# A change to a kernel

A Trainium2 kernel in raw Bass. Each change is traced through the code before it is run; then its result is given, and at the end why.

## The inputs

From the reference program:

~~~python
D_MODEL = 1024
BATCH = 1
SEQ = 1024
DEPTH = 2
CTX_LEN = 256
GRID_W = 64
F32 = jnp.float32
GLA_HEADS = 4
GLA_DK = 64
GLA_DV = 64
GLA_GATE_RANK = 16
GLA_GATE_NORM = 16.0
GLA_CHUNK = 64
DIFF_HEADS = 4
DIFF_DH = 32
DIFF_DV = 2 * DIFF_DH
SWA_HEADS = 8
SWA_KV_HEADS = 2
SWA_Q_PER_KV = SWA_HEADS // SWA_KV_HEADS
SWA_DH = 64
WINDOW = 128
BLOCK = 128
ROPE_BASE = 10000.0
GLA_QK_W = GLA_HEADS * GLA_DK
GLA_V_W = GLA_HEADS * GLA_DV
DIFF_QK_W = DIFF_HEADS * 2 * DIFF_DH
DIFF_V_W = DIFF_HEADS * DIFF_DV
SWA_Q_W = SWA_HEADS * SWA_DH
SWA_KV_W = SWA_KV_HEADS * SWA_DH
IN_SPLITS = (GLA_QK_W, GLA_QK_W, GLA_V_W, GLA_V_W, GLA_GATE_RANK, GLA_GATE_RANK,
             DIFF_QK_W, DIFF_QK_W, DIFF_V_W, SWA_Q_W, SWA_KV_W, SWA_KV_W)
IN_WIDTH = 2 * GLA_QK_W + 2 * GLA_V_W + 2 * GLA_GATE_RANK + 2 * DIFF_QK_W + DIFF_V_W + SWA_Q_W + 2 * SWA_KV_W
MIX_WIDTH = GLA_V_W + DIFF_V_W + SWA_Q_W
FFN_HIDDEN = ((8 * D_MODEL // 3 + 255) // 256) * 256
def setup_inputs(seed: int = 0) -> dict:
    key = jax.random.key(seed)
    ks = jax.random.split(key, 20)
    D = D_MODEL
    def nrm(k, shape, s):
        return jax.random.normal(k, shape, F32) * s
    return {
        'x': nrm(ks[0], (BATCH, SEQ, D), 1.0),
        'c': nrm(ks[1], (BATCH, D), 1.0),
        'ctx': nrm(ks[2], (BATCH, CTX_LEN, D), 1.0),
        'c_ctx': nrm(ks[3], (D,), 1.0),
        'w_ada': nrm(ks[4], (DEPTH, D, 6 * D), 0.5 * D ** -0.5),
        'b_ada': nrm(ks[5], (DEPTH, 6 * D), 0.02),
        'w_in': nrm(ks[6], (DEPTH, D, IN_WIDTH), D ** -0.5),
        'w_gla_gate': nrm(ks[7], (DEPTH, 2, GLA_GATE_RANK, GLA_QK_W), GLA_GATE_RANK ** -0.5),
        'b_gla_gate': nrm(ks[8], (DEPTH, 2, GLA_QK_W), 0.1),
        'gla_norm_g': 1.0 + nrm(ks[9], (DEPTH, GLA_DV), 0.02),
        'diff_lambda': nrm(ks[10], (DEPTH, 4, DIFF_DH), 0.1),
        'diff_norm_g': 1.0 + nrm(ks[11], (DEPTH, DIFF_DV), 0.02),
        'swa_sink': nrm(ks[12], (DEPTH, SWA_HEADS), 0.5),
        'w_out': nrm(ks[13], (DEPTH, MIX_WIDTH, D), MIX_WIDTH ** -0.5 * DN_BETA),
        'ln_g': 1.0 + nrm(ks[14], (DEPTH, 2, D), 0.02),
        'ln_b': nrm(ks[15], (DEPTH, 2, D), 0.02),
        'w_ffn_gate': nrm(ks[16], (DEPTH, D, FFN_HIDDEN), D ** -0.5),
        'w_ffn_up': nrm(ks[17], (DEPTH, D, FFN_HIDDEN), D ** -0.5),
        'w_ffn_down': nrm(ks[18], (DEPTH, FFN_HIDDEN, D), FFN_HIDDEN ** -0.5 * DN_BETA),
    }
def setup_inputs(seed=0):
    import zlib
    import numpy as np
    out = dict(_drawn_inputs(seed))
    spreads = {}
    factors = {'ctx': 5.035,
     'b_ada': 4.993,
     'w_gla_gate': 7.588,
     'b_gla_gate': 8.0,
     'gla_norm_g': 51.24,
     'diff_lambda': 8.0,
     'diff_norm_g': 44.266,
     'swa_sink': 200.0}
    for name, (base, spread) in spreads.items():
        noise = np.random.default_rng([zlib.crc32(name.encode()), seed]).standard_normal(out[name].shape)
        drawn = base * np.exp(spread * noise) if base else spread * noise
        out[name] = __import__('jax').numpy.asarray(drawn.astype(out[name].dtype))
    for name, factor in factors.items():
        out[name] = (out[name] * factor).astype(out[name].dtype)
    return out
~~~

## The kernel

This version passes the check below. Parts that the changes do not touch are left out, as marked.

~~~python
import math
from contextlib import ExitStack
import concourse.bass as bass
import concourse.mybir as mybir
F32 = mybir.dt.float32
F32R = mybir.dt.float32r
I32 = mybir.dt.int32
ALU = mybir.AluOpType
ACT = mybir.ActivationFunctionType
AX = mybir.AxisListType
P = 128
LAYERS = 2
D = 1024
KT = D // P
N_CTX, N_LAT = 256, 1024
T = N_CTX + N_LAT
CTX_TILES, LAT_TILES = N_CTX // P, N_LAT // P
TILES = CTX_TILES + LAT_TILES
BANK = 512
# ... lines 20 to 23 left out
FFN_GROUPS = FFN_TILES // 2
LATE_TILES = list(range(TILES - 4, TILES))
# ... lines 26 to 29 left out
IN_TILES = 15
# ... lines 31 to 41 left out
NCH = T // CH
LEVELS = [64, 32, 16, 8, 4, 2, 1]
DIFF_HEADS, DIFF_DH = 4, 32
EARLY_HEADS = 3
SWA_HEADS, SWA_Q_PER_KV, SWA_DH = 8, 4, 64
SWA_KEYS = N_CTX + 3 * P
Q_RING = 4
EPS = 1e-6
ALPHA = (2.0 * LAYERS) ** 0.25
def peeled(eng, first, end, body):
    body(first, True)
    if end - first > 1:
        with eng.Fori(first + 1, end) as i:
            body(i, False)
def wait_apart(eng, sem, value, passed):
    eng.wait_ge(sem, value)
    eng.sem_inc(passed, 1)
def wait_count(eng, sem, value):
    if not isinstance(value, int) or value > 0:
        eng.wait_ge(sem, value)
class Live:
    def __init__(self, r, units, before):
        self.r, self.units, self.before = r, units, before
# ... lines 65 to 71 stand in the diff
            step(i, r, Live(r, units, (i - first) * units))
    if end > first + inline:
# ... lines 74 to 81 stand in the diff
    def ps(name, shape):
        return ctx.enter_context(nc.psum_tensor(name, shape, F32))
    def sem(name):
        return nc.alloc_semaphore(phase + name)
    return sb, ps, sem
def product(pe, out, st_hi, st_lo, mv_hi, mv_lo, start, stop):
    pe.matmul(out, st_hi, mv_hi, start=start, stop=False)
# ... lines 89 to 91 left out
    sb, _, sem = allocators(nc, ctx, f"in_w{layer}_")
    nm = f"in_w{layer}_"
# ... lines 94 to 101 left out
    sb, _, sem = allocators(nc, ctx, f"ring{layer}_")
# ... lines 103 to 109 left out
def first_norm(nc, t, res):
    with nc.cleanup_on_exit(), ExitStack() as ctx:
        sb, ps, sem = allocators(nc, ctx, "first_")
        uhi, ulo, ident, silu_c, weights = res["uhi"], res["ulo"], res["ident"], res["silu_c"], res["in_weights"]
        MOD_CHUNKS = 4
        WR = 3
        TURNS = 3
        GROUPS = [range(0, 4), range(4, 8), range(8, TILES)]
        units = [(g, kp) for g in range(len(GROUPS)) for kp in range(KT // 2)]
# ... lines 119 to 121 left out
        W = sb("first_ada_w", [P, WR, KT, BANK])
        B = sb("first_ada_b", [P, MOD_CHUNKS, P])
        R = sb("first_rows", [P, MOD_CHUNKS, P])
        mods = sb("first_mods", [P, MOD_CHUNKS, 4, 2])
        h = sb("first_h", [P, TILES, D])
        stats = sb("first_stats", [P, TILES, 2, 6])
        mv = sb("first_mv", [P, TILES, 2])
        sd = sb("first_sd", [P, TILES])
        rstd = sb("first_rstd", [P, TILES])
        nmu = sb("first_nmu", [P, TILES])
        eps = sb("first_eps", [P, 1])
        TR = ps("first_tr", [P, TURNS, 2, BANK])
# ... lines 134 to 137 left out
        h_in = [sem(f"h_in{i}") for i in range(TILES)]
        product_done, row_done, rows_turned, mods_done = sem("product_done"), sem("row_done"), sem("rows_turned"), sem("mods_done")
        st_done, mv_done, sd_done, rs_done, nm_done = sem("st_done"), sem("mv_done"), sem("sd_done"), sem("rs_done"), sem("nm_done")
        normed, turned, u_done, hi_done, lo_pool, lo_dve = (
            sem("normed"), sem("turned"), sem("u_done"), sem("hi_done"), sem("lo_pool"), sem("lo_dve"))
# ... lines 143 to 147 left out
        def columns(u):
            tiles = GROUPS[units[u][0]]
            return slice(tiles[0] * P, (tiles[-1] + 1) * P)
        def parts(u):
            return slice(2 * units[u][1], 2 * units[u][1] + 2)
        def modulated(u):
            first = 2 * (u % 4)
            return W[:, 1 + u // 4 % 2, first:first + 2, 0:len(GROUPS[units[u][0]]) * P]
        def factor(which, k, stream):
            return mods[:, 2 * which + k // 4, k % 4, 1 - stream:2 - stream]
        @block.sync
        def _(sp):
            def load_tile(i):
                src = t["ctx"][i * P:(i + 1) * P, :] if i < CTX_TILES else t["x"][(i - CTX_TILES) * P:(i - CTX_TILES + 1) * P, :]
                sp.dma_start(h[:, i, :], src).then_inc(h_in[i], 16)
            def load_chunk(c):
# ... lines 164 to 166 left out
                for j in range(4):
                    part = slice(c * BANK + j * P, c * BANK + (j + 1) * P)
# ... lines 169 to 197 left out
        def _(pe):
# ... lines 199 to 211 left out
            def turn(u):
                g, kp = units[u]
                pe.wait_ge(normed, GROUPS[g][-1] + 1)
                if u >= TURNS:
                    pe.wait_ge(u_done, u - TURNS + 1)
                for kk in range(2):
                    for a, i in enumerate(GROUPS[g]):
                        mm = pe.transpose(TR[:, u % TURNS, kk, a * P:(a + 1) * P], h[:, i, (2 * kp + kk) * P:(2 * kp + kk + 1) * P], ident[:, :])
                mm.then_inc(turned, 1)
# ... lines 221 to 295 left out
def norm_tiles(nc, t, res, kind, layer, tiles, last):
    with nc.cleanup_on_exit(), ExitStack() as ctx:
        sb, ps, sem = allocators(nc, ctx, f"norm_{kind}{layer}_")
        nm = f"norm_{kind}{layer}_"
# ... lines 300 to 306 left out
        first_pair, end_pair = tiles[0] // 2, tiles[-1] // 2 + 1
# ... lines 308 to 311 left out
        uhi, ulo, ident = res["uhi"], res["ulo"], res["ident"]
# ... lines 313 to 330 left out
        TR = ps(nm + "tr", [P, 2, KT, P])
# ... lines 332 to 349 left out
        st_done, mv_done, sd_done, rs_done, nm_done, normed = (
            [sem(n + str(j)) for j in range(2)] for n in ("st_done", "mv_done", "sd_done", "rs_done", "nm_done", "normed"))
        centered, h_done = sem("centered"), sem("h_done")
        turned, u_done, u_hi, u_lo = sem("turned"), sem("u_done"), sem("u_hi"), sem("u_lo")
# ... lines 354 to 382 left out
        def stagger(eng, step):
            back = SPLIT if modulated else NEXT
            staggered(eng, first_pair, end_pair, 2, back, step, inline=end_pair - first_pair)
# ... lines 386 to 493 left out
            def inverse(i, u, j):
                s = u % 2
                dve.wait_ge(sd_done[j], count(i, u))
                dve.reciprocal(rstd[:, s, j:j + 1], sd[:, s, j:j + 1]).then_inc(rs_done[j], 1)
                dve.wait_ge(rs_done[j], count(i, u))
# ... lines 499 to 605 left out
            def step(i, r, live):
                if attn and live(0) and not first_tile(i, r):
                    s = r % 2
                    pool.wait_ge(mix_hi, count(i, r))
                    pool.tensor_tensor(mlo[:, s, :, :], mix[:, :, :], mhi[:, s, :, :].bitcast(F32), ALU.subtract).then_inc(mix_lo, 1)
                if modulated and live(SPLIT) and not late(i, r - SPLIT):
                    u, s = r - SPLIT, (r - SPLIT) % 2
                    at = bass.ds(i * 2 * P + u * P, P)
                    pool.wait_ge(u_hi, count(i, u))
                    pool.tensor_tensor(ulo[:, :, at], x[:, s, :].rearrange("p (k n) -> p k n", k=KT), uhi[:, :, at].bitcast(F32), ALU.subtract).then_inc(u_lo, 1)
# ... lines 616 to 621 left out
        sb, ps, sem = allocators(nc, ctx, f"in{layer}_")
        nm = f"in{layer}_"
        uhi, ulo, ident = res["uhi"], res["ulo"], res["ident"]
# ... lines 625 to 663 left out
        units = [0, 1, "A", "B"] + list(range(2, IN_TILES))
        LAST = IN_TILES - 1
# ... lines 666 to 979 left out
    nm = f"outproj{layer}_"
# ... lines 981 to 1000 left out
    nm = f"head{layer}_"
# ... lines 1002 to 1012 left out
    for part, dst in enumerate((ghi, glo)):
        sp.dma_start(dst.bitcast(F32), t["gates"][part, :, h, :, :]).then_inc(done, 16)
def load_keys_and_queries(sp, t, h, kq, done):
    for rows, a, b in ((slice(0, 64), T_GK, T_GQ), (slice(64, P), T_GQ, T_GK)):
# ... lines 1017 to 1024 left out
    sb, _, sem = allocators(nc, ctx, f"early{layer}_")
    nm = f"early{layer}_"
# ... lines 1027 to 1040 left out
    rows = slice(HEAD_DK + 64 * h, HEAD_DK + 64 * h + 64)
    for j, part in enumerate((0, 1, 0)):
        sp.dma_start(dst[32 * j:32 * j + 32, :, :].bitcast(F32), t["heads"][part, rows, 0:T].rearrange("(a p) n -> p a n", p=32)).then_inc(done, 16)
def load_differential_queries(sp, t, dst, column, done):
    for j, part in enumerate((0, 0, 1)):
# ... lines 1046 to 1049 left out
        sb, ps, sem = allocators(nc, ctx, f"gla{layer}_")
        nm = f"gla{layer}_"
        ident = res["ident"]
        H, STEPS, RING = 4, 5, 3
# ... lines 1054 to 1058 left out
        NA, t0 = NCH - C0, C0 * P
        head = res["head"][layer]
        square = head["lv"]
# ... lines 1062 to 1065 left out
        E = sb(nm + "E", [P, 2, 2, T])
# ... lines 1067 to 1071 left out
        V = sb(nm + "V", [P, NCH, 2 * P])
        KT_ = sb(nm + "KeT", [P, NCH, P])
        S = sb(nm + "S", [P, 2, NCH, HALF])
# ... lines 1075 to 1080 left out
        block_mean = sb(nm + "block_mean", [P, P])
        eps = sb(nm + "eps", [P, 1])
        sd = sb(nm + "sd", [P, 2, 2 * NCH])
        rs = sb(nm + "rs", [P, 2, 2 * NCH])
# ... lines 1085 to 1121 left out
        for name, engine in ((("output", H - 1), "act"), (("mean", 1), "act"), (("root", 1), "dve")):
            plan(name, engine, 1)
        at = {name: n for n, name in enumerate(order)}
# ... lines 1125 to 1314 left out
            def mean(i):
                s = slot(("mean", i))
                pe.wait_ge(squared, i + 1)
                pe.wait_ge(load["bm"], 16)
                for c in ASKED:
                    mm = pe.matmul(U[:, s, 2 * c:2 * c + 2], square[:, chunk(c)], block_mean[:, 0:P:HALF], start=True, stop=True)
                mm.then_inc(unit_done, 1)
            def root(i):
                s = slot(("root", i))
                pe.wait_ge(rs_done, i + 1)
                for c in ASKED:
                    for half, rows in enumerate((UP, DOWN)):
                        spread = rs[:, i, 2 * c + half:2 * c + half + 1].to_broadcast([P, HALF])
                        mm = pe.matmul(U[rows, s, chunk(c)], spread, ident[:, :], start=True, stop=True)
                mm.then_inc(unit_done, 1)
# ... lines 1330 to 1462 left out
            def weigh(g, k):
                if g >= NS:
                    return
                h, p = divmod(g, STEPS)
                ls = levels_of(g)
                if k >= max(1, len(ls)):
                    return
                dve.wait_ge(e_done, first_piece[g + 1])
                if p == 0:
                    dve.wait_ge(kq_in[h % 2], 64 * (h // 2 + 1))
                    if h >= 2:
                        dve.wait_ge(unit_done, made(("output", h - 2)))
                    dve.tensor_tensor(XAB[:, h % 2, 0, :], E[:, g % 2, 0, :], kq[h % 2][:, 1, :], ALU.mult).then_inc(x_dve, 1)
                else:
                    l = ls[k]
                    m, v = LEVELS[l], level_number(h, l)
                    if v >= RING:
                        dve.wait_ge(unit_done, made(("level",) + divmod(v - RING, len(LEVELS))))
                    dve.tensor_tensor(halves(X[:, v % RING, t0:], m)[:, :, 1, :], halves(E[:, g % 2, l % 2, t0:], m)[:, :, 1, :],
                                      halves(kq[h % 2][:, 1, t0:], m)[:, :, 1, :], ALU.mult).then_inc(x_dve, 1)
# ... lines 1483 to 1519 left out
                dve.tensor_tensor(out[:, i, t0:], out[:, i, t0:], U[:, at[("root", i)] % 2, t0:T], ALU.mult).then_inc(dve_took, 1)
# ... lines 1521 to 1553 left out
    sb, _, sem = allocators(nc, ctx, f"local{layer}_")
    nm = f"local{layer}_"
# ... lines 1556 to 1560 left out
        "V": sb(nm + "V", [P, TILES + 1, 2 * SWA_DH]),
# ... lines 1562 to 1566 left out
    for part in range(2):
# ... lines 1568 to 1572 left out
    for half in range(2):
        rows = slice(64 * half, 64 * half + 64)
# ... lines 1575 to 1578 left out
def sliding_window_attention(nc, t, res, layer, tiles):
    with nc.cleanup_on_exit(), ExitStack() as ctx:
        sb, ps, sem = allocators(nc, ctx, f"swa{layer}_")
        nm = f"swa{layer}_"
        ident = res["ident"]
        H, J = SWA_HEADS, SWA_Q_PER_KV
        LAG, RING, PTS = 2, 3, 9
        scale = SWA_DH ** -0.5
        groups = [(b, tile, g) for b, tile in enumerate(tiles) for g in range(2)]
# ... lines 1588 to 1591 left out
        khh, kll, qhl, bias, V, sink = (local[n] for n in ("khh", "kll", "qhl", "bias", "V", "sink"))
# ... lines 1593 to 1597 left out
        den = sb(nm + "den", [P, RING, J])
        es = sb(nm + "es", [P, RING, J])
        den2 = sb(nm + "den2", [P, RING, J])
        rden = sb(nm + "rden", [P, RING, J])
        pr = nc.alloc_sbuf_tensor_at(nm + "p", [P, RING, J, SWA_KEYS], F32, offset=early["start"])
        oT = nc.alloc_sbuf_tensor_at(nm + "oT", [P, 2, BANK], F32, offset=early["start"] + 4 * RING * J * SWA_KEYS)
        pT = sb(nm + "pT", [P, PTS, BANK])
        AR = 3
        W = nc.alloc_sbuf_tensor_at(nm + "ada_w", [P, AR, KT, BANK], F32, offset=outproj["start"])
        B = sb(nm + "ada_b", [P, AR, P])
# ... lines 1608 to 1610 left out
        SC = ps(nm + "scores", [P, 2, 2 * BANK])
        TR = ps(nm + "tr", [P, 2, BANK])
# ... lines 1613 to 1615 left out
        scores, shifted, exp_done = sem("scores"), sem("shifted"), sem("exp_done")
        sarg_done, es_done, den_done, rden_done, p_done = sem("sarg_done"), sem("es_done"), sem("den_done"), sem("rden_done"), sem("p_done")
        turned, act_copied, dve_copied, pv_done, o_done = sem("turned"), sem("act_copied"), sem("dve_copied"), sem("pv_done"), sem("o_done")
# ... lines 1619 to 1630 left out
        def chunks_at(b):
            first = sum(shares[:b])
# ... lines 1633 to 1655 left out
        def _(sp):
            def load_chunk(n):
# ... lines 1658 to 1663 left out
                for j in range(4):
                    part = slice(c * BANK + j * P, c * BANK + (j + 1) * P)
# ... lines 1666 to 1711 left out
        def _(pe):
# ... lines 1713 to 1729 left out
            def turn(m, c):
                x = first_turn[m] + c
                if c == 0:
                    pe.wait_ge(p_done, J * (m + 1))
                if x >= 2:
                    pe.wait_ge(act_copied if by_act(x - 2) else dve_copied, copies(x - 2, by_act(x - 2)))
                for j in range(J):
                    mm = pe.transpose(TR[:, x % 2, j * P:(j + 1) * P], pr[:, m % RING, j, c * P:(c + 1) * P], ident[:, :])
                mm.then_inc(turned, 1)
            def weigh(b, c):
                last = c == key_tiles[2 * b] - 1
                if c == 0 and b == 0:
                    pe.wait_ge(v_in, 16)
                if c == 0 and b >= 2:
                    pe.wait_ge(o_done, b - 1)
                if c == 0 and shares[b]:
                    pe.wait_ge(row_done, chunks_at(b)[-1] + 1)
                pe.wait_ge(act_copied, copies(first_turn[2 * b + 1] + c, True))
                pe.wait_ge(dve_copied, copies(first_turn[2 * b + 1] + c, False))
                for g in range(2):
                    x = first_turn[2 * b + g] + c
                    rows = slice(64 * g, 64 * g + 64)
                    mm = pe.matmul(O[rows, b % 2, :], V[:, key_tile(2 * b, c), rows], pT[:, x % PTS, :], start=(c == 0), stop=last)
                mm.then_inc(pv_done, 1)
# ... lines 1754 to 1778 left out
        def _(act):
# ... lines 1780 to 1788 left out
            def take(m, c):
                x = first_turn[m] + c
                act.wait_ge(turned, x + 1)
                if x >= PTS:
                    act.wait_ge(pv_done, weighed_before(x - PTS))
                act.copy(pT[:, x % PTS, :], TR[:, x % 2, :]).then_inc(act_copied, 1)
# ... lines 1795 to 1802 left out
            def store_chunk(n):
                l, c = chunks[n]
                act.wait_ge(row_done, n + 1)
                for j in range(4):
                    part = slice(c * BANK + j * P, c * BANK + (j + 1) * P)
# ... lines 1808 to 1841 left out
        def _(dve):
# ... lines 1843 to 1846 left out
            def shift(n, j):
                b, tile, g = groups[n]
# ... lines 1849 to 1852 left out
                if u >= 2:
                    dve.wait_ge(exp_done, u - 1)
                if j == 0 and n >= RING:
                    dve.wait_ge(es_done, n - RING + 1)
                dve.tensor_tensor_reduce(sneg[:, u % 2, 0:keys], SC[:, u % 2, 256:256 + keys], bias[:, variant(tile), 0:keys], -scale,
                                         nsink[:, h:h + 1], ALU.add, ALU.min, neg[:, n % RING, j:j + 1]).then_inc(shifted, 1)
            def sink_argument(n):
                g = groups[n][2]
                dve.wait_ge(shifted, J * (n + 1))
                dve.tensor_tensor(sarg[:, n % RING, :], sink[:, g * J:(g + 1) * J], neg[:, n % RING, :], ALU.add).then_inc(sarg_done, 1)
            def denominators(n):
                r = n % RING
                dve.wait_ge(es_done, n + 1)
                dve.wait_ge(exp_done, J * (n + 1))
                dve.tensor_tensor(den2[:, r, :], den[:, r, :], es[:, r, :], ALU.add).then_inc(den_done, 1)
# ... lines 1868 to 1870 left out
                dve.reciprocal(rden[:, r, :], den2[:, r, :]).then_inc(rden_done, 1)
            def take(m, c):
                x = first_turn[m] + c
                dve.wait_ge(turned, x + 1)
                if x >= PTS:
                    dve.wait_ge(pv_done, weighed_before(x - PTS))
                dve.tensor_copy(pT[:, x % PTS, :], TR[:, x % 2, :]).then_inc(dve_copied, 1)
            def row(b, n):
# ... lines 1879 to 1882 left out
                dve.tensor_tensor(R[:, n % AR, :], O[:, b % 2, k * P:(k + 1) * P], B[:, n % AR, :], ALU.add).then_inc(row_done, 1)
            for s in range(len(slots)):
# ... lines 1885 to 1892 left out
                if s >= 1 and c < turns_of(m) and not by_act(first_turn[m] + c):
                    take(m, c)
                if s >= 1 and c % 2 == 0 and chunk_of(m, c) is not None:
                    row(m // 2, chunk_of(m, c))
def differential_attention(nc, t, res, layer, tiles):
    with nc.cleanup_on_exit(), ExitStack() as ctx:
        sb, ps, sem = allocators(nc, ctx, f"diff{layer}_")
        nm = f"diff{layer}_"
        ident = res["ident"]
        H = DIFF_HEADS
        UN = 2 * H
        TURN, REST, WEIGH = 2, 3, 4
        lam_init = 0.8 - 0.6 * math.exp(-0.3 * layer)
        scale = DIFF_DH ** -0.5
        first_pair, end_pair = tiles[0] // 2, tiles[-1] // 2 + 1
        first_latent = CTX_TILES // 2
        KEYCH = [(0, 512), (512, 512), (1024, 256)]
        t0, tn = tiles[0] * P, len(tiles) * P
        ks = sb(nm + "k", [96, UN - 2 * EARLY_HEADS, T], F32R)
        early = res["early"]
        qs = [early["queries"], sb(nm + "q", [96, UN, P], F32R)]
        def key_rows(u):
            return early["keys"][:, u, :] if u < 2 * EARLY_HEADS else ks[:, u - 2 * EARLY_HEADS, :]
        V = sb(nm + "V", [P, TILES, 2 * P])
        lprod = sb(nm + "lprod", [P, 2, DIFF_DH])
        lsum = sb(nm + "lsum", [P, 2])
        lexp = sb(nm + "lexp", [P, 2])
        ldiff = sb(nm + "ldiff", [P, 1])
        nlam = sb(nm + "nlam", [P, 1])
        lamv, g1 = early["lamv"], early["g"]
        block_mean = sb(nm + "block_mean", [P, P])
        mx = sb(nm + "mx", [P, 2])
        ng = sb(nm + "negmax", [P, 2])
        den = sb(nm + "den", [P, 2, TILES, H])
        rden = sb(nm + "rden", [P, 2])
# ... lines 1928 to 1934 stand in the diff
        oT, stored = early["mixed"], early["diff_stored"]
        SC = ps(nm + "scores", [P, 2, 3 * BANK])
        TR = ps(nm + "tr", [P, 2, BANK])
        const_in, v_in = sem("const_in"), sem("v_in")
        k_in = early["k_in"] + [sem(f"k_in{h}") for h in range(EARLY_HEADS, H)]
        q_in = [early["q_in"], sem("q_in1")]
        lam, lam_exp = sem("lam"), sem("lam_exp")
        passed = sem("passed")
        scores, max_done, neg_done, exp_done, rden_done, ratio_done, w1_done, w_done = (
            sem("scores"), sem("max_done"), sem("neg_done"), sem("exp_done"), sem("rden_done"), sem("ratio_done"), sem("w1_done"), sem("w_done"))
        turned = [sem(f"turned{g}") for g in range(3)]
        copied = [sem(f"copied{g}") for g in range(3)]
        pv_done, half_done, o_done = sem("pv_done"), sem("half_done"), sem("o_done")
# ... lines 1948 to 1953 stand in the diff
            return (i - first_pair) * UN + u + 1
        def is_ctx(i):
            return isinstance(i, int) and i == 0
        def groups(i):
# ... lines 1958 to 1967 stand in the diff
            return bass.ds(i * 2 + u // H, 1)
        @block.sync
        def _(sp):
            def body(i, first):
                for s in range(2):
                    if not first:
                        sp.wait_ge(scores, 2 * (done(i, s * H + H - 1) - UN))
                    if not first or s:
                        load_differential_queries(sp, t, qs[s], i * 2 * P + s * P, q_in[s])
                    else:
                        for h in range(EARLY_HEADS, H):
                            load_differential_keys(sp, t, ks[:, 2 * (h - EARLY_HEADS):2 * (h - EARLY_HEADS) + 2, :], h, k_in[h])
            peeled(sp, first_pair, end_pair, body)
# ... lines 1981 to 1995 stand in the diff
                wait_count(pe, exp_done, 2 * (done(i, r) - 1) + c - 1)
                for a, n in KEYCH[:1 if is_ctx(i) else 3]:
# ... lines 1998 to 2003 stand in the diff
                        pe.wait_ge(q_in[r // H], (i - first_pair) * 48 + 48)
                    if isinstance(i, int):
                        pe.wait_ge(k_in[r % H], 48)
                    score(i, r, 0)
                if live(REST) and not is_ctx(i):
                    u = r - REST
# ... lines 2010 to 2016 stand in the diff
                    pe.wait_ge(copied[0], done(i, u))
# ... lines 2018 to 2030 stand in the diff
                    u = r - TURN
                    pe.wait_ge(w_done, done(i, u))
                    wait_count(pe, copied[0], done(i, u) - 1)
                    if not is_ctx(i):
                        wait_count(pe, copied[2], third(i, u) - 1)
                    turn(i, u, 0)
# ... lines 2037 to 2058 stand in the diff
                    act.wait_ge(neg_done, 2 * (done(i, r) - 1) + c + 1)
                    if c == 0:
# ... lines 2061 to 2092 stand in the diff
            def step(i, r, live):
                keys = (CTX_TILES if is_ctx(i) else TILES) * P
                if live(1):
                    u = r - 1
                    if is_ctx(i) or (live.starts and u < 4):
                        wait_count(pool, turned[1], done(i, u) - 4)
                    else:
                        pool.wait_ge(turned[2], third(i, u) - 4)
                    wait_apart(pool, ratio_done, done(i, u), passed)
                    w = W[:, u % 4, 0:keys]
# ... lines 2103 to 2109 stand in the diff
                dve.wait_ge(early["lam_in"], 48)
                for a in range(2):
                    dve.tensor_tensor(lprod[:, a, :], lamv[:, 2 * a, :], lamv[:, 2 * a + 1, :], ALU.mult).then_inc(lam, 1)
                dve.tensor_scalar(g1[:, :], g1[:, :], 1.0 - lam_init, None, ALU.mult).then_inc(lam, 1)
                dve.wait_ge(lam, 3)
                dve.reduce_sum(lsum[:, :], lprod[:, :, :], AX.X).then_inc(lam, 1)
                dve.wait_ge(lam_exp, 1)
                dve.tensor_tensor(ldiff[:, :], lexp[:, 1:2], lexp[:, 0:1], ALU.subtract).then_inc(lam, 1)
                dve.wait_ge(lam, 5)
                dve.tensor_scalar(nlam[:, :], ldiff[:, :], -lam_init, None, ALU.add).then_inc(lam, 1)
                dve.wait_ge(lam, 6)
            def maximum(i, r, c):
                keys = (CTX_TILES if is_ctx(i) else TILES) * P
# ... lines 2123 to 2168 stand in the diff
        nm = f"ffn{layer}_"
        uhi, ulo, ident = res["uhi"], res["ulo"], res["ident"]
        outproj, late_h, norm_gate = res["outproj"], res["late_h"], res["norm_gate"]
        G = FFN_GROUPS
        passes = [[CHUNKS[0]] if last else [CHUNKS[0], CHUNKS[2]], [CHUNKS[1]]]
        WIDTH = sum(tn for _, tn in passes[0])
        Q = 2 * G
# ... lines 2176 to 2178 left out
        normed_tiles = sorted(tt for t0, tn in passes[0] for tt in range(t0 // P, (t0 + tn) // P))
        NT = len(normed_tiles)
        left_tiles = [tt for t0, tn in passes[1] for tt in range(t0 // P, (t0 + tn) // P)]
        NL = len(left_tiles)
# ... lines 2183 to 2214 left out
        TR = res["sums"][:, 1, :].rearrange("p (k n) -> p k n", n=P)
# ... lines 2216 to 2227 left out
        nm_done, normed = sem("nm_done"), sem("normed")
        turned, u_done, u_hi, u_lo, u_rest = sem("turned"), sem("u_done"), sem("u_hi"), sem("u_lo"), sem("u_rest")
# ... lines 2230 to 2238 left out
        turns = [TR[:, :, :], GT[:, :, :].rearrange("p a (k n) -> p (a k) n", n=P)]
# ... lines 2240 to 2250 left out
        def turned_of(k):
            return turns[(k - NT) % 2] if k >= NT else TR
        def chunks_of(q, f):
            return passes[q // G]
        def columns(q, f, c):
            first = sum(tn for _, tn in chunks_of(q, f)[:c])
            return slice(first, first + chunks_of(q, f)[c][1])
# ... lines 2258 to 2292 left out
        def _(sp):
            def load_weight(q, j):
# ... lines 2295 to 2299 left out
                first = (q % G * 6 + j) * P
# ... lines 2301 to 2544 left out
            def turn(k):
                pe.wait_ge(normed, k + 1)
                if k == 0:
                    pe.wait_ge(late_u, LATE)
                if k > NT:
                    pe.wait_ge(u_done, k - 1)
                for i in range(KT):
                    mm = pe.transpose(turned_of(k)[:, i, :], x_of(k)[:, i * P:(i + 1) * P], ident[:, :])
                mm.then_inc(turned, 1)
# ... lines 2554 to 2664 left out
            def inverse(k, j):
                dve.wait_ge(sd_done[j], k + 1)
                if j == 1 and k:
                    dve.wait_ge(normed, k)
                dve.reciprocal(rstd[:, j:j + 1], sd[:, j:j + 1]).then_inc(rs_done[j], 1)
                dve.wait_ge(rs_done[j], k + 1)
# ... lines 2671 to 2824 left out
def build(nc, t):
    with ExitStack() as outer:
        outer.enter_context(nc.allow_non_contiguous_dma(reason="columns of modulation and gate biases: a few KB"))
        ident = outer.enter_context(nc.sbuf_tensor("ident", [P, P], F32))
        res = {"ident": ident, "silu_c": outer.enter_context(nc.sbuf_tensor("silu_c", [P, KT, 2], F32))}
# ... lines 2830 to 2836 left out
        def operand(ctx, name):
            res["uhi"] = ctx.enter_context(nc.sbuf_tensor(name + "_uhi", [P, KT, T], F32R))
            res["ulo"] = ctx.enter_context(nc.sbuf_tensor(name + "_ulo", [P, KT, T], F32R))
        everything = list(range(TILES))
        res["head"] = [first_head_buffers(nc, layer) for layer in range(LAYERS)]
        for layer in range(LAYERS):
# ... lines 2843 to 2851 left out
            with nc.cleanup_on_exit():
# ... lines 2853 to 2860 left out
                with nc.cleanup_on_exit(), ExitStack() as ctx:
                    operand(ctx, f"second{layer}")
                    res["ring"] = raw_ring(nc, ctx, layer)
                    with ExitStack() as inner:
                        res["late_h"] = inner.enter_context(nc.sbuf_tensor(f"late{layer}_h", [P, len(LATE_TILES), D], F32))
                        res["norm_gate"] = nc.alloc_sbuf_tensor_at(f"norm_gate{layer}", [P, 2, D], F32, offset=nc.sbuf_base)
                        res["sums"] = inner.enter_context(nc.psum_tensor(f"sums{layer}", [P, 2, D], F32))
# ... lines 2868 to 2882 left out
    rows = N_LAT // grid_w
# ... lines 2884 to 2923 left out
    at = np.cumsum([0, 256, 256, 256, 256, 16, 16, 256, 256, 256, 512, 128, 128])
    gq, gk, gv, go, z, _, dq, dk, dv, sq, sk, sv = [np.arange(a, b) for a, b in zip(at[:-1], at[1:])]
    z = np.arange(at[4], at[4] + 2 * GATE_RANK)
    turn = np.concatenate([np.arange(0, 16), np.arange(32, 48), np.arange(16, 32), np.arange(48, 64)])
    sq = np.concatenate([sq[h * 64 + turn] for j in range(4) for h in (j, 4 + j)])
    sk = np.concatenate([sk[h * 64 + turn] for h in range(2)])
    columns = np.concatenate([gq, gk, go, dq, dk, sq, sk])
# ... lines 2931 to 2933 left out
    groups = [tiled(np.asarray(w)).reshape(LAYERS, FFN_GROUPS, 2, P, D) for w in (w_ffn_gate, w_ffn_up)]
# ... lines 2935 to 2962 left out
~~~

## The check

Each version is built for the chip and then run in the instruction-level simulator with its race detector on. The run must end, and the outputs must be finite and agree with the reference within bounds. A version can fail by a data race, a semaphore race, a deadlock, NaN or inf, wrong values, a read of memory that it has not written, or a refusal by the build. The simulator fills memory that was never written with NaN and refuses most reads of bytes that still belong to an earlier tile.

## Change 1, to the kernel above

~~~diff
--- before.py
+++ after.py
@@ -65,7 +65,7 @@
         self.starts = before == 0
     def __call__(self, lag):
         return self.r - lag < self.units and (self.before is None or self.r - lag >= -self.before)
-def staggered(eng, first, end, units, lag, step, inline=1):
+def staggered(eng, first, end, units, lag, step, inline=1, drain=True):
     inline = min(inline, end - first)
     for i in range(first, first + inline):
         for r in range(units):
@@ -74,8 +74,9 @@
         with eng.Fori(first + inline, end) as i:
             for r in range(units):
                 step(i, r, Live(r, units, None))
-    for r in range(units, units + lag):
-        step(end - 1, r, Live(r, units, (end - 1 - first) * units))
+    if drain:
+        for r in range(units, units + lag):
+            step(end - 1, r, Live(r, units, (end - 1 - first) * units))
 def allocators(nc, ctx, phase):
     def sb(name, shape, dt=F32):
         return ctx.enter_context(nc.sbuf_tensor(name, shape, dt))
@@ -1928,7 +1929,6 @@
         ratio = sb(nm + "ratio", [P, 2])
         dsq = sb(nm + "dsq", [P, TILES, H])
         ms = sb(nm + "ms", [P, 2, TILES, 2])
-        rs = sb(nm + "rs", [P, 2, TILES, 2])
         E = sb(nm + "e", [P, 4, 2, T])
         W = sb(nm + "w", [P, 4, T])
         WT = sb(nm + "wT", [P, 2, T])
@@ -1948,6 +1948,7 @@
         dsq_done, sq_done, mean_done, ms_done, rms_done, inv_done, spread_done, normed = (
             sem("dsq_done"), sem("sq_done"), sem("mean_done"), sem("ms_done"), sem("rms_done"), sem("inv_done"), sem("spread_done"),
             sem("normed"))
+        sq0_done, root_set = sem("sq0_done"), sem("root_set")
         block = ctx.enter_context(nc.Block())
         units = (end_pair - first_pair) * UN
         def done(i, u):
@@ -1958,10 +1959,23 @@
             return [(0, 1), (1, 1)] if is_ctx(i) else [(0, 3), (3, 4), (7, 3)]
         def third(i, u):
             return done(i, u) - (first_latent - first_pair) * UN
-        def stagger(eng, step):
+        def stagger(eng, step, drain):
             if first_pair < first_latent:
                 staggered(eng, first_pair, first_latent, UN, WEIGH, step)
-            staggered(eng, first_latent, end_pair, UN, WEIGH, step)
+            staggered(eng, first_latent, end_pair, UN, WEIGH, step, drain=drain)
+        last_pair, last_tile = end_pair - 1, TILES - 1
+        BEFORE, LAST, ALL = tiles[:-1], tiles[-1:], tiles
+        def third_of(u):
+            return SC[:, 1, (u - 6) * BANK:(u - 6) * BANK + 3 * P]
+        def weighed(u):
+            return SC[:, 1, 2 * BANK + (u - 5) * P:2 * BANK + (u - 4) * P]
+        def means(i, part):
+            return SC[:, i, 2 * BANK + 3 * P + 2 * part[0]:2 * BANK + 3 * P + 2 * part[-1] + 2]
+        def columns(part):
+            return slice(part[0] * P, (part[-1] + 1) * P)
+        def of_tiles(part):
+            return slice(part[0], part[-1] + 1)
+        FIRST_HALF, SECOND_HALF = tiles[:len(tiles) // 2], tiles[len(tiles) // 2:]
         def first_step(i, r):
             return isinstance(i, int) and i == first_pair and r == 0
         def tile_of(i, u):
@@ -1981,15 +1995,15 @@
             load_local_keys_and_values(sp, t, res["local"], layer)
             for b in range(Q_RING):
                 load_local_queries(sp, t, res["local"], b, tiles[b])
-            for i in range(2):
-                sp.wait_ge(normed, i + 1)
+            for n, i in enumerate((1, 0)):
+                sp.wait_ge(normed, 2 * n + 2)
                 sp.dma_start(t["mix"][(2 + i) * P:(3 + i) * P, t0:t0 + tn], oT[:, i, t0:t0 + tn]).then_inc(stored, 16)
         @block.tensor
         def _(pe):
-            def turn(i, u, g):
+            def turn(i, u, g, out=None):
                 a, n = groups(i)[g]
                 for c in range(n):
-                    mm = pe.transpose(TR[:, g % 2, c * P:(c + 1) * P], W[:, u % 4, (a + c) * P:(a + c + 1) * P], ident[:, :])
+                    mm = pe.transpose((TR[:, g % 2, :] if out is None else out)[:, c * P:(c + 1) * P], W[:, u % 4, (a + c) * P:(a + c + 1) * P], ident[:, :])
                 mm.then_inc(turned[g], 1)
             def score(i, r, c):
                 h = r % H
@@ -1998,6 +2012,23 @@
                     n = min(n, N_CTX) if is_ctx(i) else n
                     mm = pe.matmul(SC[:, c, a:a + n], qs[r // H][:, 2 * h + c, :], key_rows(2 * h + c)[:, a:a + n], start=True, stop=True)
                 mm.then_inc(scores, 1)
+            def weigh(i, u, out):
+                h = u % H
+                n = (groups(i)[-1][0] + groups(i)[-1][1]) // 2
+                for c in range(n):
+                    for half in range(2):
+                        k = half * n + c
+                        mm = pe.matmul(out[64 * half:64 * half + 64, :], V[:, k, 64 * h:64 * h + 64],
+                                       WT[:, u % 2, k * P:(k + 1) * P], start=(c == 0), stop=(c == n - 1))
+                mm.then_inc(pv_done, 1)
+            def mean(i, part):
+                for n, c in enumerate(part):
+                    mm = pe.matmul(means(i, part)[:, 2 * n:2 * n + 2], E[:, 0, i, c * P:(c + 1) * P], block_mean[:, 0:P:64], start=True, stop=True)
+                mm.then_inc(mean_done, 1)
+            def spread(i, part):
+                for c in part:
+                    mm = pe.matmul(SC[:, i, c * P:(c + 1) * P], E[:, 1, i, c * P:(c + 1) * P], ident[:, :], start=True, stop=True)
+                mm.then_inc(spread_done, 1)
             def step(i, r, live):
                 if live(0):
                     if r % H == 0:
@@ -2010,7 +2041,7 @@
                     pe.wait_ge(copied[0], done(i, u))
                     turn(i, u, 2)
                 if live(WEIGH):
-                    u, h = r - WEIGH, (r - WEIGH) % H
+                    u = r - WEIGH
                     if isinstance(i, int) and i == first_pair and u == 0:
                         pe.wait_ge(v_in, 16)
                     pe.wait_ge(copied[1], done(i, u) + (1 if live(REST) else 0))
@@ -2018,13 +2049,7 @@
                     wait_count(pe, o_done, done(i, u) - 1)
                     if not is_ctx(i):
                         pe.wait_ge(copied[2], third(i, u))
-                    n = (groups(i)[-1][0] + groups(i)[-1][1]) // 2
-                    for c in range(n):
-                        for half in range(2):
-                            k = half * n + c
-                            mm = pe.matmul(TR[64 * half:64 * half + 64, 1, 0:P], V[:, k, 64 * h:64 * h + 64],
-                                           WT[:, u % 2, k * P:(k + 1) * P], start=(c == 0), stop=(c == n - 1))
-                    mm.then_inc(pv_done, 1)
+                    weigh(i, u, TR[:, 1, 0:P])
                 if live(0):
                     score(i, r, 1)
                 if live(TURN):
@@ -2037,22 +2062,61 @@
                     wait_count(pe, copied[1], done(i, u) - 1)
                     wait_count(pe, o_done, done(i, u) - (1 if live.starts and u == 0 else 2))
                     turn(i, u, 1)
-            stagger(pe, step)
+            stagger(pe, step, False)
+            i = last_pair
+            pe.wait_ge(copied[0], done(i, 5))
+            turn(i, 5, 2)
+            pe.wait_ge(copied[1], done(i, 5))
+            pe.wait_ge(o_done, done(i, 3))
+            pe.wait_ge(copied[2], third(i, 4))
+            weigh(i, 4, TR[:, 1, 0:P])
+            pe.wait_ge(w_done, done(i, 6))
+            pe.wait_ge(copied[2], third(i, 5))
+            turn(i, 6, 0)
+            pe.wait_ge(o_done, done(i, 4))
+            turn(i, 6, 1)
+            pe.wait_ge(exp_done, 2 * units)
+            turn(i, 6, 2, third_of(6))
+            weigh(i, 5, weighed(5))
+            pe.wait_ge(copied[0], done(i, 6))
+            pe.wait_ge(copied[1], done(i, 6))
+            pe.wait_ge(copied[2], third(i, 6))
+            weigh(i, 6, weighed(6))
+            pe.wait_ge(w_done, done(i, 7))
+            for g in range(3):
+                turn(i, 7, g, third_of(7) if g == 2 else None)
             pe.wait_ge(const_in, 16)
-            for i in range(2):
-                pe.wait_ge(sq_done, i + 1)
-                for c in tiles:
-                    mm = pe.matmul(TR[:, i, 2 * c:2 * c + 2], E[:, 0, i, c * P:(c + 1) * P], block_mean[:, 0:P:64], start=True, stop=True)
-                mm.then_inc(mean_done, 1)
-            for i in range(2):
-                pe.wait_ge(inv_done, i + 1)
-                for c in tiles:
-                    for half in range(2):
-                        mm = pe.matmul(SC[64 * half:64 * half + 64, i, c * P:(c + 1) * P], rs[:, i, c, half:half + 1].to_broadcast([P, 64]), ident[:, :], start=True, stop=True)
-                mm.then_inc(spread_done, 1)
+            pe.wait_ge(sq_done, 1)
+            mean(1, BEFORE)
+            for g in range(2):
+                pe.wait_ge(copied[g], done(i, 7))
+            pe.wait_ge(copied[2], third(i, 7))
+            weigh(i, 7, weighed(7))
+            pe.wait_ge(sq0_done, 1)
+            mean(0, ALL)
+            pe.wait_ge(sq_done, 2)
+            mean(1, LAST)
+            pe.wait_ge(o_done, units)
+            pe.wait_ge(inv_done, 1)
+            spread(1, BEFORE)
+            pe.wait_ge(inv_done, 3)
+            spread(1, LAST)
+            spread(0, FIRST_HALF)
+            spread(0, SECOND_HALF)
         @block.scalar
         def _(act):
             act.dma_start(V[:, :, :], t["vals"][0:T, V_DIFF:V_DIFF + 2 * P].rearrange("(c p) f -> p c f", p=P)).then_inc(v_in, 16)
+            def take(i, u, g, src=None):
+                a, n = groups(i)[g]
+                act.wait_ge(turned[g], third(i, u) if g == 2 else done(i, u))
+                if g == 0:
+                    wait_count(act, pv_done, done(i, u) - 2)
+                act.copy(WT[:, u % 2, a * P:(a + n) * P], (TR[:, g % 2, :] if src is None else src)[:, 0:n * P]).then_inc(copied[g], 1)
+            def square(part):
+                act.activation(E[:, 0, 1, columns(part)], oT[:, 1, columns(part)], ACT.Square).then_inc(sq_done, 1)
+            def root(i, part, n):
+                act.wait_ge(ms_done, n)
+                act.activation(ms[:, i, of_tiles(part), :], ms[:, i, of_tiles(part), :], ACT.Sqrt).then_inc(rms_done, 1)
             def step(i, r, live):
                 keys = (CTX_TILES if is_ctx(i) else TILES) * P
                 def exponentials(c):
@@ -2061,32 +2125,33 @@
                         wait_count(act, w_done, done(i, r) - 4)
                     act.activation(E[:, r % 4, c, 0:keys], SC[:, c, 0:keys], ACT.Exp, bias=ng[:, c:c + 1], scale=-1.0,
                                    accum_out=den[:, c, tile_of(i, r), r % H:r % H + 1].rearrange("p a b -> p (a b)")).then_inc(exp_done, 1)
-                def take(u, g):
-                    a, n = groups(i)[g]
-                    act.wait_ge(turned[g], third(i, u) if g == 2 else done(i, u))
-                    if g == 0:
-                        wait_count(act, pv_done, done(i, u) - 2)
-                    act.copy(WT[:, u % 2, a * P:(a + n) * P], TR[:, g % 2, 0:n * P]).then_inc(copied[g], 1)
                 if live(0):
                     exponentials(0)
                 if live(TURN):
-                    take(r - TURN, 0)
-                    take(r - TURN, 1)
+                    take(i, r - TURN, 0)
+                    take(i, r - TURN, 1)
                 if live(0):
                     exponentials(1)
                 if live(TURN) and not is_ctx(i):
-                    take(r - TURN, 2)
+                    take(i, r - TURN, 2)
                 if first_step(i, r):
                     act.wait_ge(lam, 4)
                     act.activation(lexp[:, :], lsum[:, :], ACT.Exp).then_inc(lam_exp, 1)
-            stagger(act, step)
+            stagger(act, step, False)
+            act.wait_ge(o_done, units - 4)
+            act.wait_ge(w_done, units - 3)
+            square(BEFORE)
+            for u in (6, 7):
+                for g in range(3):
+                    take(last_pair, u, g, third_of(u) if g == 2 else None)
+                if u == 6:
+                    act.wait_ge(dsq_done, 1)
+                    act.activation(lexp[:, 0:1], dsq[:, last_tile, 0:1], ACT.Sqrt).then_inc(root_set, 1)
+            root(1, BEFORE, 1)
             act.wait_ge(o_done, units)
-            act.wait_ge(w_done, units)
-            for i in range(2):
-                act.activation(E[:, 0, i, t0:t0 + tn], oT[:, i, t0:t0 + tn], ACT.Square).then_inc(sq_done, 1)
-            for i in range(2):
-                act.wait_ge(ms_done, i + 1)
-                act.activation(ms[:, i, tiles[0]:, :], ms[:, i, tiles[0]:, :], ACT.Sqrt).then_inc(rms_done, 1)
+            square(LAST)
+            root(0, ALL, 2)
+            root(1, LAST, 3)
         @block.gpsimd
         def _(pool):
             pool.dma_start(block_mean[:, :], t["block_mean"]).then_inc(const_in, 16)
@@ -2103,7 +2168,7 @@
                     pool.tensor_scalar(w, E[:, u % 4, 1, 0:keys], ratio[:, u % 2:u % 2 + 1], 1.0, ALU.mult, ALU.mult).then_inc(w1_done, 1)
                     pool.wait_ge(w1_done, done(i, u))
                     pool.tensor_tensor(w, w, E[:, u % 4, 0, 0:keys], ALU.add).then_inc(w_done, 1)
-            stagger(pool, step)
+            stagger(pool, step, True)
         @block.vector
         def _(dve):
             def difference():
@@ -2123,46 +2188,68 @@
                 n = 2 * (done(i, r) - 1) + c + 1
                 dve.wait_ge(scores, n)
                 dve.tensor_scalar(SC[:, c, 0:keys], SC[:, c, 0:keys], -scale, 3e38, ALU.mult, ALU.min, accum_out=ng[:, c:c + 1]).then_inc(neg_done, 1)
+            def factor(i, u):
+                b = u % 2
+                at = (tile_of(i, u), slice(u % H, u % H + 1))
+                dve.wait_ge(exp_done, 2 * done(i, u))
+                dve.reciprocal(rden[:, b:b + 1], den[:, 1, at[0], at[1]].rearrange("p a b -> p (a b)")).then_inc(rden_done, 1)
+                dve.wait_ge(rden_done, done(i, u))
+                wait_count(dve, w_done, done(i, u) - 2)
+                dve.scalar_tensor_tensor(ratio[:, b:b + 1], den[:, 0, at[0], at[1]].rearrange("p a b -> p (a b)"), nlam[:, 0:1], rden[:, b:b + 1], ALU.mult, ALU.mult).then_inc(ratio_done, 1)
+            def gather(i, u, src):
+                h = u % H
+                rows, other = slice(64 * (h % 2), 64 * (h % 2) + 64), slice(64 - 64 * (h % 2), 128 - 64 * (h % 2))
+                at = bass.ds(i * 2 * P + u // H * P, P)
+                dve.wait_ge(pv_done, done(i, u))
+                dve.tensor_copy(oT[rows, h // 2, at], src[rows, :]).then_inc(half_done, 1)
+                dve.wait_ge(half_done, done(i, u))
+                dve.tensor_tensor(oT[rows, h // 2, at], oT[rows, h // 2, at], src[other, :], ALU.add).then_inc(o_done, 1)
+            def with_eps(i, part, n):
+                dve.wait_ge(mean_done, n)
+                dve.scalar_tensor_tensor(ms[:, i, of_tiles(part), :], dsq[:, of_tiles(part), 2 * i:2 * i + 2], EPS,
+                                         means(i, part).rearrange("p (c a) -> p c a", a=2), ALU.mult, ALU.add).then_inc(ms_done, 1)
+            def inverse(i, part, n):
+                dve.wait_ge(rms_done, n)
+                dve.reciprocal(E[:, 1, i, columns(part)].rearrange("p (m n) -> p m n", n=64),
+                               ms[:, i, of_tiles(part), :].rearrange("p c a -> p (c a)").unsqueeze(2).to_broadcast([P, 2 * len(part), 64])).then_inc(inv_done, 1)
+            def scale_by(i, part, n):
+                o = oT[:, i, columns(part)]
+                dve.wait_ge(spread_done, n)
+                dve.scalar_tensor_tensor(o, o, g1[:, 0:1], SC[:, i, columns(part)], ALU.mult, ALU.mult).then_inc(normed, 1)
             def step(i, r, live):
                 if live(0):
                     maximum(i, r, 0)
                 if live(1):
-                    u, b = r - 1, (r - 1) % 2
-                    at = (tile_of(i, u), slice(u % H, u % H + 1))
-                    dve.wait_ge(exp_done, 2 * done(i, u))
-                    dve.reciprocal(rden[:, b:b + 1], den[:, 1, at[0], at[1]].rearrange("p a b -> p (a b)")).then_inc(rden_done, 1)
-                    dve.wait_ge(rden_done, done(i, u))
-                    wait_count(dve, w_done, done(i, u) - 2)
-                    dve.scalar_tensor_tensor(ratio[:, b:b + 1], den[:, 0, at[0], at[1]].rearrange("p a b -> p (a b)"), nlam[:, 0:1], rden[:, b:b + 1], ALU.mult, ALU.mult).then_inc(ratio_done, 1)
+                    factor(i, r - 1)
                 if live(WEIGH):
-                    u = r - WEIGH
-                    h = u % H
-                    rows, other = slice(64 * (h % 2), 64 * (h % 2) + 64), slice(64 - 64 * (h % 2), 128 - 64 * (h % 2))
-                    at = bass.ds(i * 2 * P + u // H * P, P)
-                    dve.wait_ge(pv_done, done(i, u))
-                    dve.tensor_copy(oT[rows, h // 2, at], TR[rows, 1, 0:P]).then_inc(half_done, 1)
-                    dve.wait_ge(half_done, done(i, u))
-                    dve.tensor_tensor(oT[rows, h // 2, at], oT[rows, h // 2, at], TR[other, 1, 0:P], ALU.add).then_inc(o_done, 1)
+                    gather(i, r - WEIGH, TR[:, 1, 0:P])
                 if live(0):
                     maximum(i, r, 1)
                     if first_step(i, r):
                         difference()
             dve.wait_ge(early["gla_stored"], 32)
-            stagger(dve, step)
+            stagger(dve, step, False)
             seen = slice(tiles[0], TILES)
+            factor(last_pair, 7)
             dve.tensor_tensor(dsq[:, seen, :], den[:, 0, seen, :], den[:, 0, seen, :], ALU.mult).then_inc(dsq_done, 1)
+            gather(last_pair, 4, TR[:, 1, 0:P])
+            for u in (5, 6):
+                gather(last_pair, u, weighed(u))
+            dve.wait_ge(o_done, units - 2)
+            dve.wait_ge(w_done, units - 2)
+            dve.tensor_tensor(E[:, 0, 0, columns(ALL)], oT[:, 0, columns(ALL)], oT[:, 0, columns(ALL)], ALU.mult).then_inc(sq0_done, 1)
             dve.wait_ge(dsq_done, 1)
-            for i in range(2):
-                dve.wait_ge(mean_done, i + 1)
-                dve.scalar_tensor_tensor(ms[:, i, seen, :], dsq[:, seen, 2 * i:2 * i + 2], EPS,
-                                         TR[:, i, 2 * tiles[0]:2 * TILES].rearrange("p (c a) -> p c a", a=2), ALU.mult, ALU.add).then_inc(ms_done, 1)
-            for i in range(2):
-                dve.wait_ge(rms_done, i + 1)
-                dve.reciprocal(rs[:, i, seen, :], ms[:, i, seen, :]).then_inc(inv_done, 1)
-            for i in range(2):
-                o = oT[:, i, t0:t0 + tn]
-                dve.wait_ge(spread_done, i + 1)
-                dve.scalar_tensor_tensor(o, o, g1[:, 0:1], SC[:, i, t0:t0 + tn], ALU.mult, ALU.mult).then_inc(normed, 1)
+            with_eps(1, BEFORE, 1)
+            gather(last_pair, 7, weighed(7))
+            inverse(1, BEFORE, 1)
+            with_eps(0, ALL, 2)
+            with_eps(1, LAST, 3)
+            inverse(0, ALL, 2)
+            inverse(1, LAST, 3)
+            scale_by(1, BEFORE, 1)
+            scale_by(1, LAST, 2)
+            scale_by(0, FIRST_HALF, 3)
+            scale_by(0, SECOND_HALF, 4)
 def swiglu(nc, t, res, layer, last):
     with nc.cleanup_on_exit(), ExitStack() as ctx:
         sb, ps, sem = allocators(nc, ctx, f"ffn{layer}_")
~~~

### Trace

1. The hunks in order.
- `staggered` gains `drain=True`; with False the trailing `units..units+lag` steps vanish.
- Buffer `rs` goes; semaphores `sq0_done` and `root_set` arrive.
- `stagger` passes `drain` to the latent run only. PSUM views of `SC` ([P,2,3*BANK], six banks) arrive: `third_of`, `weighed`, `means`.
- SP stores row 1 at `normed` 2, then row 0 at 4.
- PE: `turn` takes `out`; `weigh`, `mean` and `spread` become functions; a hand-written tail replaces the drain.
- ACT: `take`, `square`, `root`; a new tail with a one-column Sqrt into `lexp`.
- Pool still drains.
- DVE: `factor`, `gather`, `with_eps`, `inverse`, `scale_by`; a new tail.

2. Which work does the missing drain leave? The last in-loop step is r = 7. PE has done scores 7, turns 0 and 1 of unit 5, turn 2 of unit 4 and weigh 3. ACT has queued take of unit 5. DVE has done `factor` 6 and `gather` 3. The PE tail begins `turn(i, 5, 2)`, `weigh(i, 4, ...)`; ACT begins takes at 6; DVE begins `factor(last_pair, 7)` and `gather(last_pair, 4, ...)`. Nothing is dropped or repeated. The context run at layer 0 keeps its drain.

3. Counts: `done(last,7)` = `units`, so done(3) = units-4, done(4) = units-3, done(5) = units-2.

4. TR banks. `turn(i, 5, 2)` writes TR 0 after `copied[0]` of 5. `weigh(i, 4, TR[:, 1, 0:P])` waits `copied[1]` of 5 and `o_done` of 3. `turn(i, 6, 0)` waits `copied[2]` of `third(i, 5)`; `turn(i, 6, 1)` waits `o_done` of 4. Turn 7 comes after `copied[0]` and `copied[1]` of 6. Each overwrite has its reader's semaphore.

5. SC half 1. `third_of(6)` is columns 0..383, `third_of(7)` 512..895; `weighed(5..7)` are 1024, 1152 and 1280, each 128 wide; `means` starts at 1408 and reaches at most 1428 of 1536. Are old scores still in use there? `pe.wait_ge(exp_done, 2 * units)` precedes the first write, and ACT's exponential follows DVE's maximum. The later `spread(1, BEFORE)` overwrites columns 0..1151, `weighed(5)` and both thirds included; `copied[2]` of 7 and `pe.wait_ge(o_done, units)` order it. `spread(1, LAST)` covers 1152..1279, also after that wait. Neither reaches `means`.

6. Accumulation bits. `weigh` starts its halves at c == 0 on partitions 0-63 and 64-127, different quadrants. PE runs each group to its end before `mean` or the next weigh starts in the same bank. The Trainium skill's PSUM page says a starting matmul clears the bank's bits, not data; no group is open then, so finished sums survive.

7. WT has two slots. `take` of 6 waits `pv_done` of 4, take of 7 that of 5. `weigh(i, 6, ...)` waits all three `copied`, as weigh 7 does; the waits for 5 came earlier.

8. E reuse. `square(BEFORE)` writes E[:, 0, 1], last used by unit 4; `w_done` at units-3 closes Pool's read. DVE's square into E[:, 0, 0] waits `w_done` at units-2. `inverse` writes E[:, 1, i], last read by Pool for unit 5, whose count is also units-2, already waited by DVE. `square(BEFORE)` reads oT of every tile but the last, complete at `o_done` units-4. The row-0 product needs units 4 and 5 of the last tile: `o_done` units-2. `square(LAST)` waits all units.

9. Deadlock? ACT: square, take 6, wait `dsq_done`, take 7, `root(1, BEFORE, 1)`. DVE reaches `dsq` after `factor` 7, which needs exponentials already issued and Pool's unit 5. Pool continues through its drain. PE turns 7 once Pool's `w_done` reaches 7, then mean(1, BEFORE) on `sq_done` 1. DVE finishes gathers 5 and 6, the row-0 square, and `with_eps(1, BEFORE, 1)` before gather 7; ACT's takes of 7 precede its root, so weigh 7 can run. Then `o_done` releases `square(LAST)`, then mean(1, LAST). No cycle remains.

10. Order of shared counts. `mean_done`: (1,BEFORE), (0,ALL), (1,LAST). DVE's `with_eps`, ACT's `root` and DVE's `inverse` use 1, 2, 3 in that order. `spread_done` runs (1,BEFORE), (1,LAST), (0,FIRST_HALF), (0,SECOND_HALF), matching 1..4. `inv_done` 1 serves the first spread and 3 the rest. SP's 2 and 4 match `normed`.

11. Values. `inverse` fills, for token partition n, 64 equal columns per tile and half, from `ms` viewed [P, 2*len, 1]. `spread` uses that [token, 128] block as stationary and `ident` as moving: out[m, n] = E[n, m], the root for row m's half. That is what the removed `rs` broadcast gave. In `with_eps`, `dsq[..., 2*i:2*i+2]` fits heads 2i and 2i+1. Only one input is in PSUM. Layer 1's tiles 2..9 index consistently through `part[0]`.

12. The ACT Sqrt into `lexp[:, 0:1]`: DVE read `lexp` for `ldiff` long before; its later `dsq_done` carries that order. `dsq` at the last tile is written. Nothing waits on `root_set`, which harms nothing.

13. Do engines meet in one bank? `weigh(i, 6, weighed(6))` and `gather` of 5 use disjoint columns of the third bank of SC half 1. The weigh waits on `copied`, not on `o_done` of 5, so nothing printed orders them. Likewise `mean(1, BEFORE)` against gathers 5 and 6, and weigh 7 against `with_eps(1, BEFORE, 1)`. The spread halves also share a bank: layer 0 splits at column 640. The Trainium skill's PSUM page says a TensorE write and a VectorE read of one bank and quadrant at one time collide, whichever bytes. On the chip this is a real exposure.

14. Would the check count it? All these pairs touch different bytes, so a byte-level detector has nothing to report; one keyed to banks would. The earlier code is not decisive: SWA's `row` reads `O[:, b % 2, k * P:(k + 1) * P]`, several pieces of one bank, but the product's waits are left out.

15. Weighing up. Bytes, counts, values and progress all close. The riskiest access is the shared bank of `weighed` and `means`; byte separation and the final `pe.wait_ge(o_done, units)` close its data hazards, not its bank hazard. If the check fails, the first report should be a bank conflict between weigh 6 and gather 5. A pass is somewhat likelier, with that conflict the one serious alternative.

Verdict before the run: it passes the check (chance of passing: 60 in 100).

### Result

The version failed with a data race.

~~~text
PsumBankConflict: PSUM bank conflict (core 0): DVE READ(diff0_scores) and the earlier PE WRITE(diff0_scores) both use PSUM bank 5, partitions 64-95, and nothing orders them: the earlier instruction is PE instruction #3708 and engine DVE is only synchronized with PE instructions through #3698.
Prior Instruction I-6197 :  PE Matmult out=[dt.float32@diff0_scores_set+199296:[[3072, 64], [1, 128]]] in=[dt.float32@diff0_wT_set+1152:[[2560, 128], [1, 128]], dt.float32@diff0_V_set+2432:[[2560, 128], [1, 64]]] start_tensor_calc=False stop_tensor_calc=True tile_size=(128, 64) tile_position=(0, 64)  update:S[diff0_pv_done]++1
Current Instruction I-7467 : DVE TensorCopy wait:S[diff0_pv_done]>=38 out=[dt.float32@early0_mixed_set+164992:[[2560, 64], [1, 128]]] in=[dt.float32@diff0_scores_set+199168:[[3072, 64], [1, 128]]]  update:S[diff0_half_done]++1
~~~

## Trying a fix

Step 13 found it: I-7467 is `gather` of 5 (`pv_done`>=38), PE #3708 the end of `weigh(i, 6, ...)`, bank 5. The repair orders those pairs, and also `spread(1, BEFORE)` after `with_eps(1, LAST, 3)` and `spread(1, LAST)` after `scale_by(1, BEFORE, 1)`; row 0 splits at a bank edge.

~~~diff
--- before.py
+++ after.py
@@ -1976,5 +1976,5 @@
         def of_tiles(part):
             return slice(part[0], part[-1] + 1)
-        FIRST_HALF, SECOND_HALF = tiles[:len(tiles) // 2], tiles[len(tiles) // 2:]
+        FIRST_HALF, SECOND_HALF = [c for c in tiles if c < BANK // P], [c for c in tiles if c >= BANK // P]
         def first_step(i, r):
             return isinstance(i, int) and i == first_pair and r == 0
@@ -2082,4 +2082,5 @@
             pe.wait_ge(copied[1], done(i, 6))
             pe.wait_ge(copied[2], third(i, 6))
+            pe.wait_ge(o_done, done(i, 5))
             weigh(i, 6, weighed(6))
             pe.wait_ge(w_done, done(i, 7))
@@ -2088,8 +2089,10 @@
             pe.wait_ge(const_in, 16)
             pe.wait_ge(sq_done, 1)
+            pe.wait_ge(o_done, done(i, 6))
             mean(1, BEFORE)
             for g in range(2):
                 pe.wait_ge(copied[g], done(i, 7))
             pe.wait_ge(copied[2], third(i, 7))
+            pe.wait_ge(ms_done, 1)
             weigh(i, 7, weighed(7))
             pe.wait_ge(sq0_done, 1)
@@ -2099,6 +2102,8 @@
             pe.wait_ge(o_done, units)
             pe.wait_ge(inv_done, 1)
+            pe.wait_ge(ms_done, 3)
             spread(1, BEFORE)
             pe.wait_ge(inv_done, 3)
+            pe.wait_ge(normed, 1)
             spread(1, LAST)
             spread(0, FIRST_HALF)
~~~

Every PE write into bank 5 now follows the last DVE read there, and row 0's first spread ends at column 511, so its reader shares no bank with the second. The new waits could deadlock, but each awaited DVE instruction stands before anything that needs the held PE work. A pass is likely; the remaining risk is a second fault in the tail that the first report hid. Chance of passing: 87 in 100.

The patched version passed the check.

The pass confirms that the six edits together leave no conflict that the check reports and no deadlock; the patched version was not run on a chip. No edit was tested alone, so the five beside the wait before `weigh(i, 6, weighed(6))` rest on the code. The fault is cured with the tail kept, but PE and DVE now take turns in bank 5, which gives up overlap there.

## Why change 1 failed

Engines must be kept apart by PSUM bank and quadrant, not by byte: the Trainium skill's PSUM page gives that rule and measures such an overlap as `PSUM_COLLISION`, status 1004, with mostly wrong reads. Before the change each product went to TR 1 behind `o_done` of the previous unit, and each row had one spread in its own SC half. A chip would be harmed whenever two such accesses overlap in time.

The trace in hindsight. Step 14 left the deciding point open: "All these pairs touch different bytes, so a byte-level detector has nothing to report; one keyed to banks would". That is true as it stands; the verdict then bet on the byte-level detector, and the message shows one keyed to banks. Step 13 had the pair and the missing wait, and step 15 named it as the likeliest first report; the weighing overrode the finding.

Step 13's other pairs, `mean(1, BEFORE)` against gathers 5 and 6, weigh 7 against `with_eps(1, BEFORE, 1)`, and the split at column 640, are unordered in the printed code too, though no run reported them. The patched version orders the first two with `o_done` and `ms_done` and splits row 0 at column 512.

Step 10 checked only counts, and step 13's list was not complete. Weigh 7 was not ordered behind gathers 5 and 6 either; the `o_done` wait before `mean(1, BEFORE)` now covers it. `spread(1, BEFORE)` waited only for `o_done` at `units` and `inv_done` 1, neither of which covers `with_eps(1, LAST, 3)`, and it writes columns 1024 to 1151 of the bank where `with_eps(1, LAST, 3)` may still be reading its means; the patched version waits for `ms_done` 3. `spread(1, LAST)` writes columns 1152 to 1279 of the bank that `scale_by(1, BEFORE, 1)` may still be reading; it now waits for `normed` 1.

To carry over. When PSUM results of successive units are packed into one bank, check that any two accesses by different engines to the same bank and quadrant, reads included, are ordered, even where the bytes are disjoint.
